# A change to a kernel

A Trainium2 kernel in Tile. Each change is traced through the code before it is run; then its result is given, and at the end why.

## The inputs

From the reference program:

~~~python
D_MODEL = 1024
BATCH = 1
SEQ = 2048
DEPTH = 1
D_PLE = 256
D_MIX = 2 * D_MODEL
ATT_HEADS = 16
ATT_KV_HEADS = 2
ATT_HEAD_DIM = 64
ATT_WIDTH = ATT_HEADS * ATT_HEAD_DIM
ATT_KV_WIDTH = ATT_KV_HEADS * ATT_HEAD_DIM
WINDOW = 128
BLOCK = 128
ROPE_DIM = ATT_HEAD_DIM // 4
ROPE_THETA = 500000.0
GLA_WIDTH = D_MIX - ATT_WIDTH
GLA_HEADS = 4
GLA_V_DIM = GLA_WIDTH // GLA_HEADS
GLA_K_DIM = GLA_V_DIM // 2
GLA_QK_WIDTH = GLA_HEADS * GLA_K_DIM
GLA_GATE_RANK = 16
GLA_GATE_NORMALIZER = 16.0
GLA_CHUNK = 64
EPS = 1e-6
SPLITS = (ATT_WIDTH, ATT_KV_WIDTH, ATT_KV_WIDTH,
          GLA_QK_WIDTH, GLA_QK_WIDTH, GLA_WIDTH,
          GLA_GATE_RANK,
          ATT_WIDTH, GLA_WIDTH)
D_IN_PROJ = sum(SPLITS)
kernel_name = 'hymba_swa_sink_gla_ple_block'
_first_inputs = setup_inputs
_drawn_inputs = setup_inputs
def setup_inputs(seed: int = 0) -> dict:
    key = jax.random.key(seed)
    ks = jax.random.split(key, 16)
    nrm = lambda k, shape, scale: jax.random.normal(k, shape, jnp.float32) * scale
    x = nrm(ks[0], (BATCH, SEQ, D_MODEL), 1.0)
    p = nrm(ks[1], (DEPTH, BATCH, SEQ, D_PLE), 1.0)
    positions = jnp.broadcast_to(jnp.arange(SEQ, dtype=jnp.int32), (BATCH, SEQ))
    return {
        'x': x,
        'p': p,
        'positions': positions,
        'norm_mix': 1.0 + nrm(ks[2], (DEPTH, D_MODEL), 0.02),
        'w_in': nrm(ks[3], (DEPTH, D_MODEL, D_IN_PROJ), D_MODEL ** -0.5),
        'attn_sinks': nrm(ks[4], (DEPTH, ATT_HEADS), 0.5),
        'w_gate_up': nrm(ks[5], (DEPTH, GLA_GATE_RANK, GLA_QK_WIDTH), GLA_GATE_RANK ** -0.5),
        'b_gate': nrm(ks[6], (DEPTH, GLA_QK_WIDTH), 0.1),
        'gla_norm': 1.0 + nrm(ks[7], (DEPTH, GLA_V_DIM), 0.02),
        'w_out': nrm(ks[8], (DEPTH, D_MIX, D_MODEL), D_MIX ** -0.5),
        'ple_norm': 1.0 + nrm(ks[9], (DEPTH, D_MODEL), 0.02),
        'w_ple_gate': nrm(ks[10], (DEPTH, D_MODEL, D_MODEL), D_MODEL ** -0.5),
        'w_ple_proj': nrm(ks[11], (DEPTH, D_PLE, D_MODEL), D_PLE ** -0.5),
        'final_norm': 1.0 + nrm(ks[12], (D_MODEL,), 0.02),
    }
def setup_inputs(seed=0):
    import zlib
    import numpy as np
    out = dict(_first_inputs(seed))
    spreads = {}
    factors = {'norm_mix': 3.774,
     'attn_sinks': 8.0,
     'b_gate': 3.459,
     'gla_norm': 7.882,
     'ple_norm': 8.0,
     'final_norm': 2.89}
    for name, (base, spread) in spreads.items():
        noise = np.random.default_rng([zlib.crc32(name.encode()), seed]).standard_normal(out[name].shape)
        drawn = base * np.exp(spread * noise) if base else spread * noise
        out[name] = __import__('jax').numpy.asarray(drawn.astype(out[name].dtype))
    for name, factor in factors.items():
        out[name] = (out[name] * factor).astype(out[name].dtype)
    return out
def setup_inputs(seed=0):
    import zlib
    import numpy as np
    out = dict(_drawn_inputs(seed))
    spreads = {}
    factors = {'attn_sinks': 25.338,
     'gla_norm': 8.595,
     'ple_norm': 200.0,
     'final_norm': 24.174,
     'p': 3.599,
     'w_ple_gate': 5.126,
     'w_ple_proj': 3.595}
    for name, (base, spread) in spreads.items():
        noise = np.random.default_rng([zlib.crc32(name.encode()), seed]).standard_normal(out[name].shape)
        drawn = base * np.exp(spread * noise) if base else spread * noise
        out[name] = __import__('jax').numpy.asarray(drawn.astype(out[name].dtype))
    for name, factor in factors.items():
        out[name] = (out[name] * factor).astype(out[name].dtype)
    return out
~~~

## The kernel

This version passes the check below. Parts that the changes do not touch are left out, as marked.

~~~python
import math
from contextlib import ExitStack
import numpy as np
import concourse.bass as bass
import concourse.tile as tile
from concourse import mybir
from concourse.masks import make_identity
from concourse._compat import with_exitstack
F32 = mybir.dt.float32
F32R = mybir.dt.float32r
BF16 = mybir.dt.bfloat16
I32 = mybir.dt.int32
U8 = mybir.dt.uint8
AF = mybir.ActivationFunctionType
ALU = mybir.AluOpType
AX = mybir.AxisListType
P = 128
S = 2048
D = 1024
KD = D // P
NT = S // P
HT = NT // 2
HTOK = HT * P
DPLE = 256
DIN = 5392
C_AQ, C_AK, C_AV = 0, 1024, 1152
C_GQ, C_GK, C_GV = 1280, 1792, 2304
C_GL, C_ZA, C_ZG = 3328, 3344, 4368
EPS = 1e-6
NEG = -1.0e30
THETA = 500000.0
SW = 272
# ... lines 33 to 38 left out
):
    nc = tc.nc
    act, dve, pool, pe = nc.scalar, nc.vector, nc.gpsimd, nc.tensor
    PSUM = bass.MemoryType.PSUM
    dram = ctx.enter_context(tc.tile_pool(name="dram", bufs=1, space=bass.MemoryType.DRAM))
    yts = [dram.tile([P, 16, P], F32, name=f"yts{t}") for t in range(NT)]
    hs = [dram.tile([P, D], F32, name=f"hs{t}") for t in range(NT)]
    cp = ctx.enter_context(tc.tile_pool(name="cp", bufs=1))
    psum = ctx.enter_context(tc.tile_pool(name="psum", bufs=2, space=PSUM))
    def pt(tag, shape=(P, 512), dtype=F32, bufs=2):
        return psum.tile(list(shape), dtype, name=tag, tag=tag, bufs=bufs)
    identr = cp.tile([P, P], F32R, name="identr")
    ident = identr.bitcast(F32)
    with tc.tile_pool(name="idp", bufs=1) as idp:
        ident0 = idp.tile([P, P], F32, name="ident0")
        make_identity(nc, ident0)
        dve.tensor_copy(identr, ident0)
    def split(h, l, src, eng=None):
        act.activation(h, src, AF.Copy)
        (eng or dve).tensor_tensor(l, src, h, op=ALU.subtract)
    def rms_scale(ss, n):
        r = small.tile([P, 1], F32, name="rms", tag="rms", bufs=4)
        pool.tensor_scalar(r, ss, 1.0 / n, EPS, op0=ALU.mult, op1=ALU.add)
        pool.tensor_tensor(r, r, mhalf, op=ALU.pow)
        return r
    small = ctx.enter_context(tc.tile_pool(name="small", bufs=2))
    mhalf = cp.tile([P, 1], F32, name="mhalf")
    dve.memset(mhalf, -0.5)
    def gemm(ps, lhs_h, lhs_l, rhs_h, rhs_l, nk):
        for k in range(nk):
            pe.matmul(ps, lhs_h(k), rhs_h(k), start=(k == 0), stop=False)
            pe.matmul(ps, lhs_h(k), rhs_l(k), start=False, stop=False)
            pe.matmul(ps, lhs_l(k), rhs_h(k), start=False, stop=(k == nk - 1))
    with ExitStack() as p1:
        kvp = p1.enter_context(tc.tile_pool(name="kvp", bufs=1))
        rawp = p1.enter_context(tc.tile_pool(name="rawp", bufs=3))
        wps = [p1.enter_context(tc.tile_pool(name=f"wp{i}", bufs=1)) for i in range(2)]
        up = p1.enter_context(tc.tile_pool(name="up", bufs=1))
        c1 = p1.enter_context(tc.tile_pool(name="c1", bufs=1))
        wk = p1.enter_context(tc.tile_pool(name="wk", bufs=1))
        uth = up.tile([P, KD, HTOK], F32R, name="uth")
        utl = up.tile([P, KD, HTOK], F32R, name="utl")
        kT = kvp.tile([P, 2, 2, (HT + 1) * P], F32R, name="kT")
        vs = kvp.tile([P, HT + 1, 2, 2, 64], F32R, name="vs")
        vd = kvp.tile([P, HT, 2, 2, 64], F32R, name="vd")
        gT = c1.tile([P, HTOK], F32R, name="gT")
        st = c1.tile([P, 4, 256], F32, name="st")
        dall = c1.tile([P, 4, NT, 2], F32, name="dall")
# ... lines 87 to 89 left out
        def w2(name, dtype=F32, shape=(P, 512)):
            return wk.tile(list(shape), dtype, name=name, tag="w2", bufs=6)
        def w4(name, dtype=F32, shape=(P, 1024)):
            return wk.tile(list(shape), dtype, name=name, tag="w4", bufs=4)
        def w1(name, dtype=F32, shape=(P, 256)):
            return wk.tile(list(shape), dtype, name=name, tag="w1", bufs=8)
        pmask = c1.tile([P, P], F32, name="pmask")
        umask = c1.tile([P, P], U8, name="umask")
        negc = c1.tile([P, 1], F32, name="negc")
        reset = c1.tile([P, 8, 64], F32, name="reset")
        sk = c1.tile([P, 16], F32, name="sk")
        nsk = c1.tile([P, 16], F32, name="nsk")
        bg = c1.tile([P, 4], F32, name="bg")
        gn = c1.tile([P, 256], F32, name="gn")
        wup = c1.tile([P, 512], F32R, name="wup")
        csC = c1.tile([P, NT, 16], F32, name="csC")
        csS = c1.tile([P, NT, 16], F32, name="csS")
        def constants():
# ... lines 108 to 136 left out
            pos_i = wk.tile([16, P], I32, name="pos_i", tag="w1", bufs=8)
            nc.scalar.dma_start(pos_i, pos.rearrange("(t p) -> t p", p=P))
            pos_f = wk.tile([16, P], F32, name="pos_f", tag="w1", bufs=8)
# ... lines 140 to 142 left out
            post = wk.tile([P, 16], F32, name="post", tag="w1", bufs=8)
            dve.tensor_copy(post, pp[:, 0:16])
            NF = 8
            ra_t = kvp.tile([P, 16, NT, NF], F32, name="ra_t", tag="pq", bufs=1)
            ki = w2("ki", I32, (P, NT, NF))
            if True:
# ... lines 149 to 169 left out
                PI = float(np.nextafter(np.float32(math.pi), np.float32(0)))
# ... lines 171 to 179 left out
        def rope(q, nh, t):
            cb = csC[:, t, :].unsqueeze(1).broadcast_to([P, nh, 16])
            s0 = csS[:, t, 0:8].unsqueeze(1).broadcast_to([P, nh, 8])
            s1 = csS[:, t, 8:16].unsqueeze(1).broadcast_to([P, nh, 8])
            a = wk.tile([P, 4, 16], F32, name="ra", tag="ra", bufs=2)[:, 0:nh, :]
            b = wk.tile([P, 4, 16], F32, name="rb", tag="rb", bufs=2)[:, 0:nh, :]
            dve.tensor_tensor(a, q[:, :, 0:16], cb, op=ALU.mult)
            dve.tensor_tensor(b[:, :, 0:8], q[:, :, 8:16], s0, op=ALU.mult)
            dve.tensor_tensor(b[:, :, 8:16], q[:, :, 0:8], s1, op=ALU.mult)
            dve.tensor_tensor(q[:, :, 0:16], a, b, op=ALU.add)
        w_v = w_in.rearrange("(k p) c -> p k c", p=P)
        slot = [0]
        def load_w(cols, fast=False):
# ... lines 193 to 195 left out
            wh = wp.tile([P, KD, SW], F32R, name="wh", tag="wh")
            wl = wp.tile([P, KD, SW], F32R, name="wl", tag="wl")
            for k0 in range(0, KD, 2):
                raw = rawp.tile([P, 2, SW], F32, name="raw", tag="raw")
# ... lines 200 to 207 left out
        def tok_gemm(ps, w, lt, c0, n):
            ts_ = slice(lt * P, lt * P + P)
            gemm(ps[:, 0:n], lambda k: uth[:, k, ts_], lambda k: utl[:, k, ts_],
                 lambda k: w[0][:, k, c0:c0 + n], lambda k: w[1][:, k, c0:c0 + n], KD)
        def tr_gemm(ps, w, c0, q):
            ts_ = slice(q * 512, q * 512 + 512)
            gemm(ps, lambda k: w[0][:, k, c0:c0 + P], lambda k: w[1][:, k, c0:c0 + P],
                 lambda k: uth[:, k, ts_], lambda k: utl[:, k, ts_], KD)
        chains = []
        def tick():
            for c in list(chains):
                if next(c, True):
                    chains.remove(c)
        def spawn(c):
            chains.append(c)
        nm = c1.tile([P, D], F32, name="nm")
        xts = {}
        def u_norm(half, lt):
            t = half * HT + lt
            xt = w4("xt")
            nc.sync.dma_start(xt, x[t * P:(t + 1) * P, :])
            junk = w2("junk", BF16, (P, 1024))
            ss = small.tile([P, 1], F32, name="ss", tag="ss", bufs=4)
            act.activation(junk, xt, AF.Square, accum_out=ss)
            rs = rms_scale(ss, D)
            xts[t] = (xt, rs)
        def u_scale(half, lt):
            xt, rs = xts[half * HT + lt]
            dve.scalar_tensor_tensor(xt, xt, rs, nm, op0=ALU.mult, op1=ALU.mult)
        def u_tr(half, lt):
            xt, _ = xts.pop(half * HT + lt)
            for g in range(2):
                tp = pt("t")
                for j in range(4):
                    pe.transpose(tp[:, j * P:(j + 1) * P], xt[:, (4 * g + j) * P:(4 * g + j + 1) * P], ident)
                split(uth[:, 4 * g:4 * g + 4, lt * P:(lt + 1) * P],
                      utl[:, 4 * g:4 * g + 4, lt * P:(lt + 1) * P],
                      tp.rearrange("p (k n) -> p k n", k=4))
        vraw_prev = [None]
        def carry_kv():
            act.activation(kT[:, :, :, 0:P], kT[:, :, :, HT * P:(HT + 1) * P], AF.Copy)
            act.activation(vs[:, 0], vs[:, HT], AF.Copy)
        def section_a(half, lt, w):
# ... lines 251 to 255 left out
            vr = wk.tile([P, 2, 64], F32, name="vr", tag="vr", bufs=2)
            dve.tensor_copy(vr, ps[:, 128:256].rearrange("p (h d) -> p h d", h=2))
            gl = wk.tile([P, 16], F32, name="gl", tag="gl", bufs=2)
# ... lines 259 to 288 left out
            dve.tensor_copy(gT[:, lt * P:(lt + 1) * P], tp2[:, 0:P])
        def za_block(wz, szas, sub, ct):
            if ct == 0:
                szas[sub] = w4("sza", shape=(P, 2, 512))
            sza = szas[sub]
            ps = pt("acc")
            tr_gemm(ps, wz, ct * P, sub)
            act.activation(sza[:, ct, :], ps, AF.Tanh, scale=0.5)
            dve.scalar_tensor_tensor(sza[:, ct, :], sza[:, ct, :], 1.0, ps, op0=ALU.add, op1=ALU.mult)
        def att_tile(half, g, wq, lt, szas):
# ... lines 299 to 309 left out
            for j in range(4):
                pe.transpose(tp[:, j * P:(j + 1) * P], stk[:, j].rearrange("p a d -> p (a d)"), identr)
            qT = w2("qT", F32R, (P, 4, P))
            act.activation(qT, tp.rearrange("p (h n) -> p h n", h=4), AF.Copy)
            yield
            sp = pt("s", (P, 4, 256), bufs=1)
            win = slice(lt * P, lt * P + 256)
            for j in range(4):
                pe.matmul(sp[:, j, :], qT[:, j, :], kT[:, kv, 0, win], start=True, stop=False)
                pe.matmul(sp[:, j, :], qT[:, j, :], kT[:, kv, 1, win], start=False, stop=True)
            s = w2("s", F32, (P, 4, P))
            act.activation(s, sp[:, :, P:256], AF.Copy)
            um = umask.unsqueeze(1).broadcast_to([P, 4, P])
            if t == 0:
                dve.copy_predicated(s, um, negc.unsqueeze(2).broadcast_to([P, 4, P]))
            else:
                dve.copy_predicated(s, um, sp[:, :, 0:P])
            hsl = slice(4 * g, 4 * g + 4)
            sm = wk.tile([P, 6, 4], F32, name="sm", tag="sm", bufs=3)
            mx, ng, es, su, dn = (sm[:, i, :] for i in range(5))
            dve.tensor_reduce(out=mx, in_=s, op=ALU.max, axis=AX.X)
            dve.scalar_tensor_tensor(ng, mx, -1.0, nsk[:, hsl], op0=ALU.mult, op1=ALU.min)
            dve.tensor_tensor(es, ng, nsk[:, hsl], op=ALU.subtract)
            act.activation(es, es, AF.Exp)
            for j in range(4):
                act.activation(s[:, j, :], s[:, j, :], AF.Exp, bias=ng[:, j:j + 1], accum_out=su[:, j:j + 1])
            dve.tensor_tensor(dn, su, es, op=ALU.add)
            dve.reciprocal(dn, dn)
            dve.scalar_tensor_tensor(s, s, 0.5, dn.unsqueeze(2).broadcast_to([P, 4, P]),
                                     op0=ALU.mult, op1=ALU.mult)
            yield
            yield
            tp = pt("t")
            for j in range(4):
                pe.transpose(tp[:, j * P:(j + 1) * P], s[:, j, :], ident)
            pq = kvp.tile([P, 4, 512], F32R, name="pq", tag="pq", bufs=1)
            split(pq[:, 0, :], pq[:, 1, :], tp)
            pmb = pmask.unsqueeze(1).broadcast_to([P, 4, P])
            for i in range(2):
                pool.tensor_tensor(pq[:, 2 + i, :].rearrange("p (h n) -> p h n", h=4),
                                   pq[:, i, :].rearrange("p (h n) -> p h n", h=4), pmb, op=ALU.mult)
            yield
            yield
            po = pt("o")
            vp = vs[:, lt, kv].rearrange("p a d -> p (a d)")
            vq = vd[:, lt, kv].rearrange("p a d -> p (a d)")
            pe.matmul(po, vp, pq[:, 0, :], start=True, stop=False)
            pe.matmul(po, vp, pq[:, 1, :], start=False, stop=False)
            pe.matmul(po, vq, pq[:, 2, :], start=False, stop=False)
            pe.matmul(po, vq, pq[:, 3, :], start=False, stop=True)
            pv = po.rearrange("p (a b n) -> p a b n", a=2, b=2)
            ot = w1("ot", shape=(P, 2, P))
            act.activation(ot[0:64], pv[64:128, :, 0, :], AF.Copy)
            act.activation(ot[64:128], pv[0:64, :, 1, :], AF.Copy)
            dve.tensor_tensor(ot[0:64], ot[0:64], pv[0:64, :, 0, :], op=ALU.add)
            dve.tensor_tensor(ot[64:128], ot[64:128], pv[64:128, :, 1, :], op=ALU.add)
            oy = w1("oy", shape=(P, 2, P))
            l2 = lt % 4
            dve.tensor_tensor(oy, ot, szas[lt // 4][:, :, l2 * P:(l2 + 1) * P], op=ALU.mult)
            nc.sync.dma_start(yts[t][:, 2 * g:2 * g + 2, :], oy)
        def gla_gates(half, h, sub, res):
            ps = pt("acc")
            pe.matmul(ps, wup[:, h * P:(h + 1) * P], gT[:, sub * 512:sub * 512 + 512], start=True, stop=True)
            e = w2("e")
            act.activation(e, ps, AF.Abs, bias=bg[:, h:h + 1])
            b = w2("b")
            dve.tensor_scalar(b, ps, bg[:, h:h + 1], 0.0, op0=ALU.add, op1=ALU.min)
            act.activation(e, e, AF.Exp, scale=-1.0)
            act.activation(e, e, AF.Ln, bias=1.0)
            dve.tensor_tensor(e, b, e, op=ALU.subtract)
            dve.tensor_tensor_scan(b, reset.rearrange("p a n -> p (a n)"), e, 0.0, ALU.mult, ALU.add)
            bv = b.rearrange("p (c two n) -> p c two n", two=2, n=64)
            t0 = half * HT + sub * 4
            act.activation(dall[:, h, t0:t0 + 4, :], bv[:, :, :, 63], AF.Exp, scale=1.0 / 16)
            la = wk.tile([P, 4], F32, name="la", tag="la", bufs=2)
            dve.tensor_copy(la, bv[:, :, 0, 63])
            dve.tensor_tensor(bv[:, :, 0, :], bv[:, :, 0, :], la.unsqueeze(2).broadcast_to([P, 4, 64]),
                              op=ALU.subtract)
            ep, em = e, w2("em")
            act.activation(ep, b, AF.Exp, scale=1.0 / 16)
            act.activation(em, b, AF.Exp, scale=-1.0 / 16)
            res[sub] = (ep, em)
        def qk_block(wqk, qks, gates, sub, j):
            if j == 0:
                qks[sub] = w4("qk", shape=(P, 2, 512))
            qk = qks[sub]
            ps = pt("acc")
            tr_gemm(ps, wqk, j * P, sub)
            if j == 0:
                dve.scalar_tensor_tensor(qk[:, 0, :], ps, 128.0 ** -0.5, gates[sub][0], op0=ALU.mult, op1=ALU.mult)
            else:
                dve.tensor_tensor(qk[:, 1, :], ps, gates[sub][1], op=ALU.mult)
        def v_block(wv, vt, lt):
            if lt % 4 == 0:
                vt[lt // 4] = w4("v", shape=(P, 4, 256))
            ps = pt("acc")
            tok_gemm(ps, wv, lt, 0, 256)
            act.activation(vt[lt // 4][:, lt % 4, :], ps[:, 0:256], AF.Copy)
        def gla_tile(half, h, wz, lt, qks, vt):
            t = half * HT + lt
# ... lines 410 to 412 left out
            v = vt[lt // 4][:, l2, :]
            tp = pt("t")
            pe.matmul(tp[:, 0:P], ki, qd, start=True, stop=True)
            pe.transpose(tp[:, P:256], ki, ident)
            ak = w1("ak", shape=(P, 2, P))
            at, kt = ak[:, 0, :], ak[:, 1, :]
            dve.tensor_tensor(at, tp[:, 0:P], pmask, op=ALU.mult)
            act.activation(kt, tp[:, P:256], AF.Copy)
            sd = w1("sd")
            if t > 0:
                dve.tensor_scalar(sd, st[:, h, :], dall[:, h, t - 1, 1:2], dall[:, h, t, 0:1],
                                  op0=ALU.mult, op1=ALU.mult)
            ps = pt("acc")
            tok_gemm(ps, wz, lt, 0, 256)
            m = w1("m")
            act.activation(m, ps[:, 0:256], AF.Tanh, scale=0.5)
            dve.scalar_tensor_tensor(m, m, 1.0, ps[:, 0:256], op0=ALU.add, op1=ALU.mult)
            pool.tensor_tensor(m, m, gn, op=ALU.mult)
            pk = pt("o")
            pe.matmul(pk[:, 0:256], kt, v, start=True, stop=True)
            if t > 0:
                dve.tensor_tensor(st[:, h, :], pk[:, 0:256], sd, op=ALU.add)
            else:
                dve.tensor_copy(st[:, h, :], pk[:, 0:256])
            po = pt("o")
            if t > 0:
                pe.matmul(po[:, 0:256], qd, sd, start=True, stop=False)
            pe.matmul(po[:, 0:256], at, v, start=(t == 0), stop=True)
            y = w1("y")
            ss = small.tile([P, 1], F32, name="ss", tag="ss", bufs=4)
            act.activation(y, po[:, 0:256], AF.Square, accum_out=ss)
            rs = rms_scale(ss, 256)
            dve.scalar_tensor_tensor(y, po[:, 0:256], rs, m, op0=ALU.mult, op1=ALU.mult)
            yield
            tq = pt("t")
            for j in range(2):
                pe.transpose(tq[:, j * P:(j + 1) * P], y[:, j * P:(j + 1) * P], ident)
            oy = w1("oyg", shape=(P, 2, P))
            act.activation(oy, tq[:, 0:256].rearrange("p (a n) -> p a n", a=2), AF.Copy)
            nc.sync.dma_start(yts[t][:, 8 + 2 * h:10 + 2 * h, :], oy)
        def run_chain(c):
            next(c)
            tick()
            spawn(c)
        A_COLS = [(C_AK, 128), (C_AV, 128), (C_GL, 16)]
        LAG = 2
        u_norm(0, 0)
        nc.sync.dma_start(nm, norm_mix.partition_broadcast(P))
        u_scale(0, 0)
        wA = load_w(A_COLS, True)
        u_norm(0, 1)
        u_scale(0, 1)
        u_tr(0, 0)
        for half in range(2):
# ... lines 467 to 470 left out
            for s_ in range(HT + LAG):
# ... lines 472 to 476 left out
                if s_ < HT:
                    a = section_a(half, s_, wA)
                    next(a)
                    if half == 0 and s_ == 0:
                        constants()
                    tick()
# ... lines 483 to 488 left out
            for i in range(4):
# ... lines 490 to 494 left out
                for kind, j in (("z", 0), ("q", 0), ("q", 1), ("z", 1), ("q", 2), ("q", 3),
                                ("q", 4), ("z", 2), ("q", 5), ("q", 6), ("z", 3), ("q", 7)):
                    if kind == "z":
                        za_block(wz, szas, j // 2, j % 2)
                        tick()
                        if i == 0 and j == 3:
                            gla_gates(half, i, 0, gates)
                    else:
                        run_chain(att_tile(half, i, wq, j, szas))
                if i > 0:
# ... lines 505 to 513 left out
                wz = load_w([(C_ZG + 256 * i, 256)])
                for sub in range(2):
                    for j in range(2):
                        qk_block(wqk, qks, gates, sub, j)
                        tick()
                    for l2 in range(4):
                        lt = sub * 4 + l2
                        if lt == 1:
                            gla_gates(half, i, 1, gates)
                        run_chain(gla_tile(half, i, wz, lt, qks, vt))
                        if half == 0 and i == 3:
                            if lt == 3:
                                wA = load_w(A_COLS)
# ... lines 527 to 533 left out
    with ExitStack() as p2:
        tpa = p2.enter_context(tc.tile_pool(name="tpa", bufs=1, reuse_waits="tile"))
        fs = p2.enter_context(tc.tile_pool(name="fs", bufs=1, reuse_waits="tile"))
        xpa = p2.enter_context(tc.tile_pool(name="xpa", bufs=1, reuse_waits="tile"))
        tpb = p2.enter_context(tc.tile_pool(name="tpb", bufs=1, reuse_waits="tile"))
        xpb = p2.enter_context(tc.tile_pool(name="xpb", bufs=1, reuse_waits="tile"))
        fp = p2.enter_context(tc.tile_pool(name="fp", bufs=1, reuse_waits="tile"))
        NS = [slice(0, 512), slice(512, 1024)]
        hp = [dram.tile([P, D], F32, name=f"hp{t}") for t in range(NT)]
        def x4(name, shape=(P, D), dtype=F32, first=False):
            if first:
                return xpa.tile(list(shape), dtype, name=name, tag="x4a", bufs=5)
            return xpb.tile(list(shape), dtype, name=name, tag="x4", bufs=12)
        def f2(name, shape=(P, 512), dtype=F32):
            return fp.tile(list(shape), dtype, name=name, tag="f2", bufs=8)
        def sub(eng, o, i0, i1):
            eng.tensor_tensor(o, i0, i1, op=ALU.subtract)
        def add(eng, o, i0, i1):
            eng.tensor_tensor(o, i0, i1, op=ALU.add)
        pn = small.tile([P, KD], F32, name="pn", tag="pn", bufs=1)
        with nc.allow_non_contiguous_dma(reason="small"):
            nc.sync.dma_start(pn, ple_norm.rearrange("(k p) -> p k", p=P))
        def t_prep(src, scale=None):
            T = []
            for k in range(4):
                first = k == 0
                raw = []
                for kk in (k, k + 4):
                    r = x4("raw2", first=True)
                    nc.sync.dma_start(r, src[kk * P:(kk + 1) * P, :])
                    if scale is not None:
                        act.activation(r, r, AF.Copy, scale=scale[:, kk:kk + 1])
                    raw.append(r)
                r0, r1 = raw
                pool_ = tpa if first else tpb
                th, tl = [pool_.tile([P, 7, 512], F32R, name=f"t{c}", tag="T", bufs=2 if first else 6) for c in "hl"]
                t1, t2, t3, t4 = (f2(f"t{i}") for i in range(4))
                sub(dve, t1, r0[:, NS[1]], r0[:, NS[0]])
                sub(dve, t2, r1[:, NS[1]], t1)
                sub(dve, t3, r1[:, NS[1]], r0[:, NS[1]])
                sub(dve, t4, r1[:, NS[0]], t2)
                for i, m, eng in ((0, r0[:, NS[0]], dve), (5, t2, pool), (6, t3, dve), (4, t1, pool),
                                    (1, r1[:, NS[0]], dve), (2, r1[:, NS[1]], pool), (3, t4, dve)):
                    split(th[:, i], tl[:, i], m, eng)
                T.append((th, tl))
            return T
        def combos(ya, yb):
            a11, a12, a21, a22 = ya[:, 0:4], ya[:, 4:8], yb[:, 0:4], yb[:, 4:8]
            C = [None] * 7
            def operand(i, src, eng):
                C[i] = x4(f"c{i}", (P, 2, 4, P), F32R)
                split(C[i][:, 0], C[i][:, 1], src, eng)
            s = fs.tile([P, 4, P], F32, name="s", tag="fs")
            operand(0, a11, dve)
            add(dve, s, a21, a22)
            sub(pool, a21, a11, a21)
            operand(4, s, dve)
            sub(dve, s, s, a11)
            operand(5, s, dve)
            operand(6, a21, pool)
            sub(dve, s, a12, s)
            operand(1, a12, pool)
            operand(2, s, dve)
            operand(3, a22, pool)
            return C
        def prod(ps, C, T, i, k):
            th, tl = T[k]
            pe.matmul(ps, C[i][:, 0, k, :], th[:, i, :], start=(k == 0), stop=False)
            pe.matmul(ps, C[i][:, 0, k, :], tl[:, i, :], start=False, stop=False)
            pe.matmul(ps, C[i][:, 1, k, :], th[:, i, :], start=False, stop=(k == 3))
        def products(C, T, q, wide, fresh):
            q11, q12, q21, q22 = q
            order = (0, 5, 6, 4, 1, 2, 3)
            if wide:
                sw = psum.tile([P, 2, 512], F32, name="sw", tag="s", bufs=1)
                bank = [pt("acc"), pt("acc"), pt("o"), pt("o"), sw[:, 0], sw[:, 1], pt("t")]
                bank = dict(zip(order, bank))
                for k in range(4):
                    for i in order:
                        prod(bank[i], C, T, i, k)
                def get(i):
                    return bank[i]
            else:
                def get(i):
                    ps = pt(("acc", "o")[order.index(i) % 2])
                    for k in range(4):
                        prod(ps, C, T, i, k)
                    return ps
            if fresh:
                act.activation(q11, get(0), AF.Copy)
                add(dve, q12, q11, get(5))
                add(dve, q21, q12, get(6))
                ps = get(4)
                add(dve, q22, q21, ps)
                add(dve, q12, q12, ps)
                add(dve, q11, q11, get(1))
                add(dve, q12, q12, get(2))
                add(dve, q21, q21, get(3))
                return
            p1, u, v = f2("p1"), f2("u"), f2("v")
            act.activation(p1, get(0), AF.Copy)
            add(pool, q11, q11, p1)
            add(dve, u, p1, get(5))
            add(pool, q12, q12, u)
            add(dve, v, u, get(6))
            add(pool, q22, q22, v)
            add(pool, q21, q21, v)
            ps = get(4)
            add(dve, q12, q12, ps)
            add(dve, q22, q22, ps)
            add(dve, q11, q11, get(1))
            add(dve, q12, q12, get(2))
            add(dve, q21, q21, get(3))
        def load_y(ps_, t):
            ys = []
            for i in range(2):
                y = x4("y", (P, KD, P), first=(ps_ == 0 and t == 0))
                nc.sync.dma_start(y, yts[t + i][:, KD * ps_:KD * ps_ + KD, :])
                ys.append(y)
            C = combos(*ys)
            xs = []
            for i in range(2):
                xt = x4("xt2")
                nc.sync.dma_start(xt, hp[t + i] if ps_ else x[(t + i) * P:(t + i + 1) * P, :])
                xs.append(xt)
            return C, xs
        def out_pair(ps_, t, C, xs, T, wide):
            q = [xs[0][:, NS[0]], xs[0][:, NS[1]], xs[1][:, NS[0]], xs[1][:, NS[1]]]
            products(C, T, q, wide, False)
            for i in range(2):
                nc.sync.dma_start((hs if ps_ else hp)[t + i], xs[i])
        def load_h(t):
            hts, ys, rss = [], [], []
            for i in range(2):
                ht = x4("ht")
                nc.sync.dma_start(ht, hs[t + i])
                y = x4("hT", (P, KD, P))
                for g in range(2):
                    tp = pt("t")
                    for j in range(4):
                        pe.transpose(tp[:, j * P:(j + 1) * P], ht[:, (4 * g + j) * P:(4 * g + j + 1) * P], ident)
                    act.activation(y[:, 4 * g:4 * g + 4, :], tp.rearrange("p (k n) -> p k n", k=4), AF.Copy)
                junk = f2("junk3", (P, D), BF16)
                ss = small.tile([P, 1], F32, name="ssh", tag="ssh", bufs=6)
                act.activation(junk, ht, AF.Square, accum_out=ss)
                rss.append(rms_scale(ss, D))
                hts.append(ht)
                ys.append(y)
            return combos(*ys), hts, rss, [load_p(t + i) for i in range(2)]
        def load_p(t):
            pi = fs.tile([P, DPLE], F32, name="pi", tag="pi", bufs=2)
            nc.sync.dma_start(pi, p_in[t * P:(t + 1) * P, :])
            pT = fs.tile([P, 2, 2, P], F32R, name="pT", tag="pT", bufs=3)
            tp = pt("t")
            for j in range(2):
                pe.transpose(tp[:, j * P:(j + 1) * P], pi[:, j * P:(j + 1) * P], ident)
            split(pT[:, 0], pT[:, 1], tp[:, 0:256].rearrange("p (k n) -> p k n", k=2))
            return pT
        def proj(pT, pp=None):
            if pp is None:
                pp = psum.tile([P, 2, 512], F32, name="pp", tag="s", bufs=1)
                pp = [pp[:, 0], pp[:, 1]]
            for ps, ns in zip(pp, NS):
                for k in range(2):
                    pe.matmul(ps, pT[:, 0, k, :], wq_[k][0][:, ns], start=(k == 0), stop=False)
                    pe.matmul(ps, pT[:, 0, k, :], wq_[k][1][:, ns], start=False, stop=False)
                    pe.matmul(ps, pT[:, 1, k, :], wq_[k][0][:, ns], start=False, stop=(k == 1))
            return pp
        def gate_pair(t, C, hts, rss, pTs, T, wide, fn):
            q = [f2(f"q{i}") for i in range(4)]
            last = t + 2 == NT
            if last:
                pps = [proj(pTs[0]), proj(pTs[1], [pt("t"), pt("t")])]
            products(C, T, q, wide, True)
            if not last:
                pps = [proj(pTs[i]) for i in range(2)]
            for i in range(2):
                pp = pps[i]
                s2 = small.tile([P, 2], F32, name="s2", tag="s2", bufs=4)
                junk = f2("junk4", (P, D), BF16)
                for n, ns in enumerate(NS):
                    o = q[2 * i + n]
                    act.activation(o, o, AF.Sigmoid, scale=rss[i])
                    dve.tensor_tensor(o, o, pp[n], op=ALU.mult)
                    add(dve if last else pool, o, o, hts[i][:, ns])
                    act.activation(junk[:, ns], o, AF.Square, accum_out=s2[:, n:n + 1])
                ss2 = small.tile([P, 1], F32, name="ss2", tag="ss2", bufs=4)
                add(dve, ss2, s2[:, 0:1], s2[:, 1:2])
                rs2 = rms_scale(ss2, D)
                for n, ns in enumerate(NS):
                    o = q[2 * i + n]
                    dve.scalar_tensor_tensor(o, o, rs2, fn[:, ns], op0=ALU.mult, op1=ALU.mult)
                    nc.sync.dma_start(out[(t + i) * P:(t + i + 1) * P, ns], o)
        NP = NT // 2
        T = t_prep(w_out[0:D, :])
        cur = load_y(0, 0)
        for ps_ in range(2):
            for pr in range(NP):
                if pr < NP - 1:
                    nxt = load_y(ps_, 2 * pr + 2)
                elif ps_ == 0:
                    Tn = t_prep(w_out[D:2 * D, :])
                    nxt = load_y(1, 0)
                else:
                    Tn = t_prep(w_ple_gate, pn)
                    nxt = load_h(0)
                out_pair(ps_, 2 * pr, *cur, T, pr in (0, NP - 1))
                cur = nxt
            T = Tn
        fn = x4("fn", first=True)
        nc.sync.dma_start(fn, final_norm.partition_broadcast(P))
        wq_ = []
        for k in range(2):
            raw = x4("raw3")
            nc.sync.dma_start(raw, w_ple_proj[k * P:(k + 1) * P, :])
            hl = [x4(f"wp{c}", dtype=F32R, first=True) for c in "hl"]
            split(hl[0], hl[1], raw, dve)
            wq_.append(hl)
        for pr in range(NP):
            if pr < NP - 1:
                nxt = load_h(2 * pr + 2)
            gate_pair(2 * pr, *cur, T, pr == 0, fn)
            cur = nxt
_INS = ["x", "p", "positions", "norm_mix", "w_in", "attn_sinks", "w_gate_up", "b_gate", "gla_norm",
        "w_out", "ple_norm", "w_ple_gate", "w_ple_proj", "final_norm"]
def kernel(**inputs):
    import concourse.bacc as _bacc
    import concourse.tile as _tile
    from concourse import mybir as _mybir
    from concourse.bass_utils import run_bass_kernel_spmd as _run
    shapes = {"x": (S, D), "p": (S, DPLE), "positions": (S,), "norm_mix": (D,), "w_in": (D, DIN),
              "attn_sinks": (16,), "w_gate_up": (16, 512), "b_gate": (512,), "gla_norm": (256,),
              "w_out": (2 * D, D), "ple_norm": (D,), "w_ple_gate": (D, D), "w_ple_proj": (DPLE, D),
              "final_norm": (D,)}
    nc = _bacc.Bacc("TRN2", target_bir_lowering=False, num_devices=1)
    arrays, args = {}, []
    for name in _INS:
        a = np.ascontiguousarray(inputs[name]).reshape(shapes[name])
        arrays[f"in_{name}"] = a
        args.append(nc.dram_tensor(f"in_{name}", a.shape, _mybir.dt.from_np(a.dtype), kind="ExternalInput").ap())
    args.append(nc.dram_tensor("out_0", (S, D), _mybir.dt.float32, kind="ExternalOutput").ap())
    with _tile.TileContext(nc, schedule_with_timeline_sim=True) as tc:
        hybrid_block_kernel(tc, *args)
    r = _run(nc, [arrays], core_ids=[0])
    return np.asarray(r.results[0]["out_0"]).reshape(1, S, D)
~~~

## The check

Each version is built for the chip and then run in the instruction-level simulator with its race detector on. The run must end, and the outputs must be finite and agree with the reference within bounds. A version can fail by a data race, a semaphore race, a deadlock, NaN or inf, wrong values, a read of memory that it has not written, or a refusal by the build. The simulator fills memory that was never written with NaN and refuses most reads of bytes that still belong to an earlier tile. Tile gives a tile its slot at its first write; tiles of one tag take their slots in the order in which the code first writes them, while other ready work may be reordered; a deadlock over slots is found when the kernel is built.

## Change 1, to the kernel above

~~~diff
--- before.py
+++ after.py
@@ -540,10 +540,10 @@
         fp = p2.enter_context(tc.tile_pool(name="fp", bufs=1, reuse_waits="tile"))
         NS = [slice(0, 512), slice(512, 1024)]
         hp = [dram.tile([P, D], F32, name=f"hp{t}") for t in range(NT)]
-        def x4(name, shape=(P, D), dtype=F32, first=False):
-            if first:
-                return xpa.tile(list(shape), dtype, name=name, tag="x4a", bufs=5)
-            return xpb.tile(list(shape), dtype, name=name, tag="x4", bufs=12)
+        def x4(name, shape=(P, D), dtype=F32):
+            return xpa.tile(list(shape), dtype, name=name, tag="x4", bufs=5)
+        def x2(name, shape=(P, 4, P), dtype=F32):
+            return xpb.tile(list(shape), dtype, name=name, tag="x2", bufs=24)
         def f2(name, shape=(P, 512), dtype=F32):
             return fp.tile(list(shape), dtype, name=name, tag="f2", bufs=8)
         def sub(eng, o, i0, i1):
@@ -553,37 +553,35 @@
         pn = small.tile([P, KD], F32, name="pn", tag="pn", bufs=1)
         with nc.allow_non_contiguous_dma(reason="small"):
             nc.sync.dma_start(pn, ple_norm.rearrange("(k p) -> p k", p=P))
-        def t_prep(src, scale=None):
-            T = []
-            for k in range(4):
-                first = k == 0
-                raw = []
-                for kk in (k, k + 4):
-                    r = x4("raw2", first=True)
-                    nc.sync.dma_start(r, src[kk * P:(kk + 1) * P, :])
-                    if scale is not None:
-                        act.activation(r, r, AF.Copy, scale=scale[:, kk:kk + 1])
-                    raw.append(r)
-                r0, r1 = raw
-                pool_ = tpa if first else tpb
-                th, tl = [pool_.tile([P, 7, 512], F32R, name=f"t{c}", tag="T", bufs=2 if first else 6) for c in "hl"]
-                t1, t2, t3, t4 = (f2(f"t{i}") for i in range(4))
-                sub(dve, t1, r0[:, NS[1]], r0[:, NS[0]])
-                sub(dve, t2, r1[:, NS[1]], t1)
-                sub(dve, t3, r1[:, NS[1]], r0[:, NS[1]])
-                sub(dve, t4, r1[:, NS[0]], t2)
-                for i, m, eng in ((0, r0[:, NS[0]], dve), (5, t2, pool), (6, t3, dve), (4, t1, pool),
-                                    (1, r1[:, NS[0]], dve), (2, r1[:, NS[1]], pool), (3, t4, dve)):
-                    split(th[:, i], tl[:, i], m, eng)
-                T.append((th, tl))
-            return T
-        def combos(ya, yb):
-            a11, a12, a21, a22 = ya[:, 0:4], ya[:, 4:8], yb[:, 0:4], yb[:, 4:8]
+        def t_prep(src, k):
+            first = k == 0
+            raw = []
+            for kk in (k, k + 4):
+                r = x4("raw2")
+                nc.sync.dma_start(r, src[kk * P:(kk + 1) * P, :])
+                raw.append(r)
+            r0, r1 = raw
+            pool_ = tpa if first else tpb
+            th, tl = [pool_.tile([P, 7, 512], F32R, name=f"t{c}", tag="T", bufs=2 if first else 6) for c in "hl"]
+            tm = x4("tm", (P, 2, 512))
+            sub(dve, tm[:, 0], r0[:, NS[1]], r0[:, NS[0]])
+            split(th[:, 0], tl[:, 0], r0[:, NS[0]], dve)
+            split(th[:, 4], tl[:, 4], tm[:, 0], pool)
+            sub(dve, tm[:, 1], r1[:, NS[1]], tm[:, 0])
+            split(th[:, 5], tl[:, 5], tm[:, 1], dve)
+            split(th[:, 1:3], tl[:, 1:3], r1.rearrange("p (a n) -> p a n", a=2), pool)
+            sub(dve, tm[:, 0], r1[:, NS[0]], tm[:, 1])
+            split(th[:, 3], tl[:, 3], tm[:, 0], pool)
+            sub(dve, tm[:, 1], r1[:, NS[1]], r0[:, NS[1]])
+            split(th[:, 6], tl[:, 6], tm[:, 1], dve)
+            return th, tl
+        def combos(A, g):
+            a11, a12, a21, a22 = [a[:, 2 * g:2 * g + 2, :] for a in A]
             C = [None] * 7
             def operand(i, src, eng):
-                C[i] = x4(f"c{i}", (P, 2, 4, P), F32R)
+                C[i] = x2(f"c{i}", (P, 2, 2, P), F32R)
                 split(C[i][:, 0], C[i][:, 1], src, eng)
-            s = fs.tile([P, 4, P], F32, name="s", tag="fs")
+            s = fs.tile([P, 2, P], F32, name="s", tag="fs", bufs=2)
             operand(0, a11, dve)
             add(dve, s, a21, a22)
             sub(pool, a21, a11, a21)
@@ -598,9 +596,11 @@
             return C
         def prod(ps, C, T, i, k):
             th, tl = T[k]
-            pe.matmul(ps, C[i][:, 0, k, :], th[:, i, :], start=(k == 0), stop=False)
-            pe.matmul(ps, C[i][:, 0, k, :], tl[:, i, :], start=False, stop=False)
-            pe.matmul(ps, C[i][:, 1, k, :], th[:, i, :], start=False, stop=(k == 3))
+            c = C[k // 2][i]
+            j = k % 2
+            pe.matmul(ps, c[:, 0, j, :], th[:, i, :], start=(k == 0), stop=False)
+            pe.matmul(ps, c[:, 0, j, :], tl[:, i, :], start=False, stop=False)
+            pe.matmul(ps, c[:, 1, j, :], th[:, i, :], start=False, stop=(k == 3))
         def products(C, T, q, wide, fresh):
             q11, q12, q21, q22 = q
             order = (0, 5, 6, 4, 1, 2, 3)
@@ -645,41 +645,49 @@
             add(dve, q12, q12, get(2))
             add(dve, q21, q21, get(3))
         def load_y(ps_, t):
-            ys = []
+            A = []
             for i in range(2):
-                y = x4("y", (P, KD, P), first=(ps_ == 0 and t == 0))
-                nc.sync.dma_start(y, yts[t + i][:, KD * ps_:KD * ps_ + KD, :])
-                ys.append(y)
-            C = combos(*ys)
-            xs = []
+                for j in range(2):
+                    y = x2("y")
+                    nc.sync.dma_start(y, yts[t + i][:, KD * ps_ + 4 * j:KD * ps_ + 4 * j + 4, :])
+                    A.append(y)
+            return A
+        def load_x(ps_, t):
+            q = []
             for i in range(2):
-                xt = x4("xt2")
-                nc.sync.dma_start(xt, hp[t + i] if ps_ else x[(t + i) * P:(t + i + 1) * P, :])
-                xs.append(xt)
-            return C, xs
-        def out_pair(ps_, t, C, xs, T, wide):
-            q = [xs[0][:, NS[0]], xs[0][:, NS[1]], xs[1][:, NS[0]], xs[1][:, NS[1]]]
+                for ns in NS:
+                    xt = x2("xt2", (P, 512))
+                    nc.sync.dma_start(xt, hp[t + i][:, ns] if ps_ else x[(t + i) * P:(t + i + 1) * P, ns])
+                    q.append(xt)
+            return q
+        def out_pair(ps_, t, C, q, T, wide):
             products(C, T, q, wide, False)
             for i in range(2):
-                nc.sync.dma_start((hs if ps_ else hp)[t + i], xs[i])
+                for n in range(2):
+                    nc.sync.dma_start((hs if ps_ else hp)[t + i][:, NS[n]], q[2 * i + n])
         def load_h(t):
-            hts, ys, rss = [], [], []
+            hts, A = [], []
             for i in range(2):
-                ht = x4("ht")
-                nc.sync.dma_start(ht, hs[t + i])
-                y = x4("hT", (P, KD, P))
-                for g in range(2):
+                ht = [x2("ht", (P, 512)) for _ in NS]
+                hn = [f2("hn") for _ in NS]
+                ss = small.tile([P, 2], F32, name="ssh", tag="ssh", bufs=4)
+                for n in range(2):
+                    nc.sync.dma_start(ht[n], hs[t + i][:, NS[n]])
+                    act.activation(hn[n], ht[n], AF.Square, accum_out=ss[:, n:n + 1])
+                s1 = small.tile([P, 1], F32, name="ss1", tag="ss1", bufs=4)
+                add(pool, s1, ss[:, 0:1], ss[:, 1:2])
+                rs = rms_scale(s1, D)
+                for n in range(2):
+                    dve.tensor_scalar(hn[n], ht[n], rs, None, op0=ALU.mult)
+                    y = x2("hT")
                     tp = pt("t")
                     for j in range(4):
-                        pe.transpose(tp[:, j * P:(j + 1) * P], ht[:, (4 * g + j) * P:(4 * g + j + 1) * P], ident)
-                    act.activation(y[:, 4 * g:4 * g + 4, :], tp.rearrange("p (k n) -> p k n", k=4), AF.Copy)
-                junk = f2("junk3", (P, D), BF16)
-                ss = small.tile([P, 1], F32, name="ssh", tag="ssh", bufs=6)
-                act.activation(junk, ht, AF.Square, accum_out=ss)
-                rss.append(rms_scale(ss, D))
-                hts.append(ht)
-                ys.append(y)
-            return combos(*ys), hts, rss, [load_p(t + i) for i in range(2)]
+                        pe.transpose(tp[:, j * P:(j + 1) * P], hn[n][:, j * P:(j + 1) * P], ident)
+                    dve.tensor_tensor(y, tp.rearrange("p (k n) -> p k n", k=4),
+                                      pn[:, 4 * n:4 * n + 4].unsqueeze(2).broadcast_to([P, 4, P]), op=ALU.mult)
+                    A.append(y)
+                hts += ht
+            return A, hts, [load_p(t + i) for i in range(2)]
         def load_p(t):
             pi = fs.tile([P, DPLE], F32, name="pi", tag="pi", bufs=2)
             nc.sync.dma_start(pi, p_in[t * P:(t + 1) * P, :])
@@ -699,7 +707,7 @@
                     pe.matmul(ps, pT[:, 0, k, :], wq_[k][1][:, ns], start=False, stop=False)
                     pe.matmul(ps, pT[:, 1, k, :], wq_[k][0][:, ns], start=False, stop=(k == 1))
             return pp
-        def gate_pair(t, C, hts, rss, pTs, T, wide, fn):
+        def gate_pair(t, C, hts, pTs, T, wide, fn):
             q = [f2(f"q{i}") for i in range(4)]
             last = t + 2 == NT
             if last:
@@ -710,13 +718,12 @@
             for i in range(2):
                 pp = pps[i]
                 s2 = small.tile([P, 2], F32, name="s2", tag="s2", bufs=4)
-                junk = f2("junk4", (P, D), BF16)
-                for n, ns in enumerate(NS):
+                for n in range(2):
                     o = q[2 * i + n]
-                    act.activation(o, o, AF.Sigmoid, scale=rss[i])
+                    act.activation(o, o, AF.Sigmoid)
                     dve.tensor_tensor(o, o, pp[n], op=ALU.mult)
-                    add(dve if last else pool, o, o, hts[i][:, ns])
-                    act.activation(junk[:, ns], o, AF.Square, accum_out=s2[:, n:n + 1])
+                    add(dve if last else pool, o, o, hts[2 * i + n])
+                    act.activation(pp[n], o, AF.Square, accum_out=s2[:, n:n + 1])
                 ss2 = small.tile([P, 1], F32, name="ss2", tag="ss2", bufs=4)
                 add(dve, ss2, s2[:, 0:1], s2[:, 1:2])
                 rs2 = rms_scale(ss2, D)
@@ -725,35 +732,50 @@
                     dve.scalar_tensor_tensor(o, o, rs2, fn[:, ns], op0=ALU.mult, op1=ALU.mult)
                     nc.sync.dma_start(out[(t + i) * P:(t + i + 1) * P, ns], o)
         NP = NT // 2
-        T = t_prep(w_out[0:D, :])
-        cur = load_y(0, 0)
+        srcs = [w_out[0:D, :], w_out[D:2 * D, :], w_ple_gate]
+        T = [t_prep(srcs[0], k) for k in range(2)]
+        A = load_y(0, 0)
+        C = [combos(A, 0)]
+        T.append(t_prep(srcs[0], 2))
+        C.append(combos(A, 1))
+        T.append(t_prep(srcs[0], 3))
+        rest = [load_x(0, 0)]
         for ps_ in range(2):
             for pr in range(NP):
                 if pr < NP - 1:
-                    nxt = load_y(ps_, 2 * pr + 2)
-                elif ps_ == 0:
-                    Tn = t_prep(w_out[D:2 * D, :])
-                    nxt = load_y(1, 0)
+                    A = load_y(ps_, 2 * pr + 2)
+                    Cn = [combos(A, 0), combos(A, 1)]
+                    rn = [load_x(ps_, 2 * pr + 2)]
                 else:
-                    Tn = t_prep(w_ple_gate, pn)
-                    nxt = load_h(0)
-                out_pair(ps_, 2 * pr, *cur, T, pr in (0, NP - 1))
-                cur = nxt
+                    if ps_ == 0:
+                        A, rn = load_y(1, 0), None
+                    else:
+                        A, *rn = load_h(0)
+                    Tn = [t_prep(srcs[ps_ + 1], k) for k in range(2)]
+                    Cn = [combos(A, 0)]
+                    Tn.append(t_prep(srcs[ps_ + 1], 2))
+                    Cn.append(combos(A, 1))
+                    Tn.append(t_prep(srcs[ps_ + 1], 3))
+                    if rn is None:
+                        rn = [load_x(1, 0)]
+                out_pair(ps_, 2 * pr, C, *rest, T, pr in (0, NP - 1))
+                C, rest = Cn, rn
             T = Tn
-        fn = x4("fn", first=True)
+        fn = x4("fn")
         nc.sync.dma_start(fn, final_norm.partition_broadcast(P))
         wq_ = []
         for k in range(2):
             raw = x4("raw3")
             nc.sync.dma_start(raw, w_ple_proj[k * P:(k + 1) * P, :])
-            hl = [x4(f"wp{c}", dtype=F32R, first=True) for c in "hl"]
+            hl = [x4(f"wp{c}", dtype=F32R) for c in "hl"]
             split(hl[0], hl[1], raw, dve)
             wq_.append(hl)
         for pr in range(NP):
             if pr < NP - 1:
-                nxt = load_h(2 * pr + 2)
-            gate_pair(2 * pr, *cur, T, pr == 0, fn)
-            cur = nxt
+                A, *rn = load_h(2 * pr + 2)
+                Cn = [combos(A, 0), combos(A, 1)]
+            gate_pair(2 * pr, C, *rest, T, pr == 0, fn)
+            C, rest = Cn, rn
 _INS = ["x", "p", "positions", "norm_mix", "w_in", "attn_sinks", "w_gate_up", "b_gate", "gla_norm",
         "w_out", "ple_norm", "w_ple_gate", "w_ple_proj", "final_norm"]
 def kernel(**inputs):
~~~

### Trace

**Step 1. The hunks, in order.**
- `x4` loses `first`: one tag `x4`, 5 slots in `xpa`. New `x2`, 24 slots in `xpb`. The old `x4` tag with 12 slots is gone.
- `t_prep(src, k)` builds one k. It has two `raw2` and one `tm` in `x4`, no f2 tiles and no scale.
- `combos(A, g)` works on half the k range. It uses `x2` tiles `[P,2,2,P]` and `s` `[P,2,P]` with bufs=2.
- `prod` indexes `C[k // 2][i]` and `j = k % 2`.
- `load_y`, `load_x`, `out_pair` work in 512-column `x2` quarters.
- `load_h` normalises before the transpose into `hn` (f2), then multiplies by `pn` into `hT`.
- `gate_pair` has no `rss`; the Square junk output goes to PSUM `pp[n]`.
- The driver interleaves `t_prep` and `combos`. `fn`, `raw3`, `wph`, `wpl` all come from `x4`.

**Step 2. Space.** `x2` holds 4·128·4 = 2048 B per slot, so 24 slots are 49152 B. The old `x4` had 12 slots of 4096 B, also 49152 B. `x4` with 5 slots of 4096 B equals the old `x4a`. `s` was 2048 B once and is now 1024 B twice. Only tiny `small` tags change: `ssh` goes from 6 to 4 slots and `ss1` adds 4. No space growth of note.

**Step 3. Does the new `t_prep` compute the same operands?** Old: t1 = r0b − r0a, t2 = r1b − t1, t3 = r1b − r0b, t4 = r1a − t2; index 4 takes t1, 5 takes t2, 6 takes t3, 3 takes t4. New: `tm[:, 0]` is t1, split to 4; `tm[:, 1]` = r1b − t1 goes to 5; `tm[:, 0]` is rewritten to r1a − t2 and goes to 3; `tm[:, 1]` is rewritten to r1b − r0b and goes to 6. `th[:, 1:3]` takes both halves of r1, as 1 and 2 did. The rewrites follow the reads in program order, so the tracked WAR dependencies order them. Values agree.

**Step 4. Does `combos` cover every k?** A is (ya first, ya second, yb first, yb second), each with 4 k blocks. Group g takes blocks 2g and 2g+1. `prod` for k=0 uses group 0 block 0, for k=1 block 1, for k=2 group 1 block 0, for k=3 group 1 block 1. These match T[k]. `sub(pool, a21, a11, a21)` alters only the group's own slice, so group 1 still finds its data intact.

**Step 5. Is the moved scale still right?** Formerly `pn` scaled the rows of w_ple_gate and `rss[i]` scaled inside the Sigmoid. Now `hn` = ht·rs per token, and after the transpose the partition is the feature within block 4n+j, multiplied by `pn[:, 4*n:4*n+4]`. `pn` was loaded as `(k p) -> p k`, so the factor fits. The product is mathematically the same, and `AF.Sigmoid` without a scale follows.

**Step 6. Are the new operands legal?** `dve.tensor_tensor(y, tp..., pn...)` has one PSUM input, which the Trainium skill's PSUM page allows. `act.activation(pp[n], o, AF.Square, ...)` writes fp32 to PSUM, a 4-byte dtype. It follows the DVE read of `pp[n]` through `o`. Pool operands in the new splits are SBUF only. No refusal is seen here.

**Step 7. Can `t_prep` run with 5 `x4` slots?** Each call holds raw, raw, tm = 3. The second call's first two raws take slots 4 and 5; its `tm` takes one that the first call frees. The first call needs nothing from the second. T has 2 slots for k=0 and 6 for k=1..3, with the next T waiting for the current pair's products. The final `Tn` is prepared before the last `out_pair` in the code, and its `x4` tiles drain once T slots free. This closes.

**Step 8. Can `x2` run in a middle pair?** At pr=3 the current pair holds 14 C tiles and 4 quarters, 18 in all. The next A takes 4, giving 22, then c tiles take 2 more and wait. The current products need no further `x2`, so they release C. The middle trips move on.

**Step 9. Does `load_h` fit beside a current pair?** It wants 4 `ht` and 4 `hT`, but 24 − 18 = 6 are free. The order is ht, ht, hT, hT, ht, ht, then a seventh tile, `hT`, waits for a C tile. Meanwhile up to two `t` banks hold transposes whose evacuation needs that `hT`, and `load_p` queues on tag `t` behind them. In a wide pair `bank` also takes `pt("t")` for product 3, later in the tag's order. Whether a C tile frees first depends on whether k=1 of product 0 may be issued before k=0 of product 3. The scheduler may reorder ready work, so this is a possible lock, left open.

**Step 10. Do `fn` and the projection weights fit in 5 `x4` slots?** First writes in code order:
- `fn` by DMA: slot 1. It is read only by the final multiply of every `gate_pair`, so it stays live.
- `raw3` for k=0: slot 2.
- `wph` for k=0: slot 3. `wpl` for k=0: slot 4. Both are read by `proj` in every pair.
- After the k=0 split, slot 2 is free. `raw3` for k=1 takes slot 5 or slot 2.
- `wph` for k=1, written by `act.activation(h, src, AF.Copy)`, takes the other one.
- `wpl` for k=1 is a sixth live tile.

Live at that point are `fn`, `wph` 0, `wpl` 0, `raw3` 1 and `wph` 1, which is 5 of 5.

**Step 11. Can any of the five be released before `wpl` 1 is written?** The write is `(eng or dve).tensor_tensor(l, src, h, op=ALU.subtract)`, which reads `raw3` 1 as `src` and `wph` 1 as `h`. So `raw3` 1 cannot be released before the instruction that needs its slot. `wph` 0 and `wpl` 0 are released after the last `proj`, and every `proj` also reads `wq_[1][1]`, that is `wpl` 1. `fn` is released after the last `gate_pair`, whose output follows `proj` too. Every one of the five waits on `wpl` 1. The removed form drew `raw3` from the 12-slot tag and kept only `fn` and four weights in the 5-slot tag, exactly 5.

**Step 12. Could older `raw2` or `tm` tiles change the count?** They could only occupy more slots. Even with all of them released, six tiles are needed and five exist. No reordering by the scheduler helps, since every one of the five waits on `wpl` 1.

**Step 13. Weighing.** The arithmetic, coverage, operand rules and space hold. Step 9 is a possible slot lock. Steps 10 to 12 give a slot cycle on every schedule: the second `wpl` tile needs a slot that `raw3` holds, and `raw3` is held until that tile is written. Both are the same class. The parts left out of the code lie in the first phase and do not touch this tag. The forecast is that the scheduler finds a deadlock over tag `x4` when the kernel is built, before any value is computed.

Verdict before the run: it deadlocks (chance of passing: 3 in 100).

### Result

The version deadlocked.

~~~text
DeadlockException: Deadlock detected!
Tile wpl_18705 (needed by I-18707, InstTensorTensor from kernel.py::58) is waiting for a slot of tag 'x4' of pool 'xpa' (bufs=5); all of that tag's slots are held by fn_18694, raw3_18702, wph_18698, wph_18704, wpl_18699.
Tile pT_18778 (needed by I-18782, InstActivation from kernel.py::57) is waiting for a slot of tag 'pT' (without tag= or offset=, a tile's tag is its name) of pool 'fs' (bufs=3); all of that tag's slots are held by pT_18427, pT_18435, pT_18770.
Tile pi_19353 (needed by I-19354, InstDMACopy from kernel.py::693) is waiting for a slot of tag 'pi' (without tag= or offset=, a tile's tag is its name) of pool 'fs' (bufs=2); all of that tag's slots are held by pi_19060, pi_19068.
Tile pp_18951 (needed by I-18952, InstMatmult from kernel.py::706) is waiting for a slot of tag 's' of pool 'psum' (bufs=1); all of that tag's slots are held by pp_18938.
Tile acc_19189 (needed by I-19190, InstMatmult from kernel.py::601) is waiting for a slot of tag 'acc' (without tag= or offset=, a tile's tag is its name) of pool 'psum' (bufs=2); all of that tag's slots are held by acc_19132, acc_19160.
Tile o_19203 (needed by I-19204, InstMatmult from kernel.py::601) is waiting for a slot of tag 'o' (without tag= or offset=, a tile's tag is its name) of pool 'psum' (bufs=2); all of that tag's slots are held by o_19146, o_19174.
If the tiles on a line above must be live at the same time, raise bufs= for their tag or give some of them another tag.
  line 797, in kernel: with _tile.TileContext(nc, schedule_with_timeline_sim=True) as tc:
~~~

## Trying a fix

Steps 10 to 12 found this fault: wpl_18705 is the sixth tile, and the five holders in tag 'x4' are fn_18694, raw3_18702, wph_18698, wph_18704 and wpl_18699. The raw rows need another tag; 'f2' already fits halves, with no added space.

~~~diff
--- before.py
+++ after.py
@@ -766,8 +766,9 @@
         wq_ = []
         for k in range(2):
-            raw = x4("raw3")
-            nc.sync.dma_start(raw, w_ple_proj[k * P:(k + 1) * P, :])
             hl = [x4(f"wp{c}", dtype=F32R) for c in "hl"]
-            split(hl[0], hl[1], raw, dve)
+            for ns in NS:
+                raw = f2("raw3")
+                nc.sync.dma_start(raw, w_ple_proj[k * P:(k + 1) * P, ns])
+                split(hl[0][:, ns], hl[1][:, ns], raw, dve)
             wq_.append(hl)
         for pr in range(NP):
~~~

Tag 'x4' now needs five live tiles in this stage, fn and four weight tiles, for five slots. The four raw halves fit in the eight f2 slots, after p1, u and v of the last out_pair, and no later f2 tile is needed to free them. No pool grows. The remaining risk is the x2 and t order of step 9, or wrong values, which the build-time deadlock would have hidden. Chance of passing: 81 in 100.

The patched version passed the check.

The run confirms that four weight tiles and `fn` fit in tag `x4` and that no second slot cycle lies behind the first; the patched version was not run on a chip. The patch cures the fault for the check and keeps the whole change. It gives up the single full-row load of each `raw3`, now two DMAs of 512 columns, and the halves share the eight `f2` slots with `hn` and `q`. No other printed place needs mending.

## Why change 1 failed

The rule comes from the message: a tile waits while all slots of its tag are held. A tile that the waiting write itself reads cannot give up its slot first. Before the change, `raw3` came from the 12-slot tag, and of the tiles of this setup block only `fn` and the four weights used `x4a`.

On a chip. The build stops while the instructions are being ordered, so no program exists and nothing reaches a chip.

The trace in hindsight. The forecast was right, by the real cause. Steps 10 and 11 decided it.

Step 9's count stands: 14 C tiles and 4 quarters hold 18 of the 24 `x2` slots, and the seventh tile of `load_h` is an `hT`. Its open doubt about a lock is answered by the patched version, which keeps that code and was built.

Step 11 is too wide where it says that the removed form kept "only `fn` and four weights in the 5-slot tag": the `raw2` tiles of `t_prep` and the first two `y` tiles also came from `x4a`. The five are the tiles of the setup block alone, and the count of six against five is not affected.

To carry over. When tags are merged or a staging tile moves to another tag, count at each first write of a tile of that tag the new tile and the tiles of the tag that cannot be released before that write, including the sources which the write itself reads, and compare the count with `bufs`.
